# A change to a kernel

A Trainium2 kernel in Tile. Each change is traced through the code before it is run; then its result is given, and at the end why.

## The inputs

From the reference program:

~~~python
D_MODEL = 1024
BATCH = 1
SEQ = 1024
DEPTH = 1
DEC_BATCH = 1
DEC_SEQ = 64
PAST_LEN = 128
CHUNK = 64
Q_BLOCK = 128
A_HEADS = 4
A_HEAD_DIM = 128
A_WIDTH = A_HEADS * A_HEAD_DIM
B_HEADS = 4
B_HEAD_DIM = 64
B_WIDTH = B_HEADS * B_HEAD_DIM
C_GROUPS = 4
C_GROUP_DIM = 64
C_WIDTH = C_GROUPS * C_GROUP_DIM
POOL_WINDOWS = (2, 4, 8, 16)
POOL_STATE = 15
D_MIX = A_WIDTH + B_WIDTH + C_WIDTH
SPLIT_SIZES = (A_WIDTH, A_WIDTH, A_WIDTH, A_WIDTH, B_WIDTH, B_WIDTH, B_WIDTH, B_WIDTH, C_WIDTH, C_WIDTH)
D_IN = 4 * A_WIDTH + 4 * B_WIDTH + 2 * C_WIDTH
N_MEM = 256
X_HEADS = 4
X_HEAD_DIM = D_MODEL // X_HEADS
EPS = 1e-6
kernel_name = 'hybrid_stream_encoder_step'
F32 = jnp.float32
_drawn_inputs = setup_inputs
def setup_inputs(seed: int = 0) -> dict:
    key = jax.random.key(seed)
    ks = jax.random.split(key, 24)
    def nrm(k, shape, scale=1.0):
        return jax.random.normal(k, shape, F32) * scale
    def gain(k, shape, s=0.05):
        return 1.0 + s * jax.random.normal(k, shape, F32)
    return {
        'x_prompt': nrm(ks[0], (BATCH, SEQ, D_MODEL)),
        'x_sample': nrm(ks[1], (DEC_BATCH, DEC_SEQ, D_MODEL)),
        'mem_prompt': nrm(ks[2], (BATCH, N_MEM, D_MODEL)),
        'cache_sb_k': nrm(ks[3], (DEPTH, DEC_BATCH, PAST_LEN, B_HEADS, B_HEAD_DIM)),
        'cache_sb_v': nrm(ks[4], (DEPTH, DEC_BATCH, PAST_LEN, B_HEADS, B_HEAD_DIM)),
        'state_hgrn': nrm(ks[5], (DEPTH, DEC_BATCH, A_HEADS, A_HEAD_DIM, A_HEAD_DIM), 0.3),
        'state_pool': nrm(ks[6], (DEPTH, DEC_BATCH, POOL_STATE, C_WIDTH)),
        'cache_mem_k': nrm(ks[7], (DEPTH, DEC_BATCH, N_MEM, X_HEADS, X_HEAD_DIM)),
        'cache_mem_v': nrm(ks[8], (DEPTH, DEC_BATCH, N_MEM, X_HEADS, X_HEAD_DIM)),
        'norm_mix_pre': gain(ks[9], (DEPTH, D_MODEL)),
        'norm_mix_post': gain(ks[10], (DEPTH, D_MODEL)),
        'w_in': nrm(ks[11], (DEPTH, D_MODEL, D_IN), D_MODEL ** -0.5),
        'hgrn_lb_logits': nrm(ks[12], (DEPTH, A_WIDTH), 0.5),
        'hgrn_onorm_g': gain(ks[13], (DEPTH, A_WIDTH)),
        'w_pool': nrm(ks[14], (DEPTH, C_GROUPS, C_GROUP_DIM, C_GROUP_DIM), C_GROUP_DIM ** -0.5),
        'pool_scale': gain(ks[15], (DEPTH, C_WIDTH), 0.1),
        'w_out': nrm(ks[16], (DEPTH, D_MIX, D_MODEL), D_MIX ** -0.5),
        'norm_x_pre': gain(ks[17], (DEPTH, D_MODEL)),
        'norm_x_post': gain(ks[18], (DEPTH, D_MODEL)),
        'norm_mem': gain(ks[19], (DEPTH, D_MODEL)),
        'w_xq': nrm(ks[20], (DEPTH, D_MODEL, D_MODEL), D_MODEL ** -0.5),
        'w_xk': nrm(ks[21], (DEPTH, D_MODEL, D_MODEL), D_MODEL ** -0.5),
        'w_xv': nrm(ks[22], (DEPTH, D_MODEL, D_MODEL), D_MODEL ** -0.5),
        'w_xo': nrm(ks[23], (DEPTH, D_MODEL, D_MODEL), D_MODEL ** -0.5),
    }
def setup_inputs(seed=0):
    import zlib
    import numpy as np
    out = dict(_drawn_inputs(seed))
    spreads = {}
    factors = {'cache_sb_k': 3.301, 'state_hgrn': 7.858}
    for name, (base, spread) in spreads.items():
        noise = np.random.default_rng([zlib.crc32(name.encode()), seed]).standard_normal(out[name].shape)
        drawn = base * np.exp(spread * noise) if base else spread * noise
        out[name] = __import__('jax').numpy.asarray(drawn.astype(out[name].dtype))
    for name, factor in factors.items():
        out[name] = (out[name] * factor).astype(out[name].dtype)
    return out
~~~

## The kernel

This version passes the check below. Parts that the changes do not touch are left out, as marked.

~~~python
from contextlib import ExitStack
import concourse.bass as bass
import concourse.tile as tile
from concourse import mybir
from concourse.masks import make_identity
from concourse._compat import with_exitstack
F32 = mybir.dt.float32
F32R = mybir.dt.float32r
BF16 = mybir.dt.bfloat16
AF = mybir.ActivationFunctionType
ALU = mybir.AluOpType
AX = mybir.AxisListType
P = 128
D = 1024
KT = D // P
SEQ = 1024
SMP = 64
T = SEQ + SMP
NT = 9
NMEM = 256
EPS = 1e-6
QSCALE = 128 ** -0.5
NEG = -1e30
PIECES = ((0, 3), (3, 6), (6, 8))
CHUNKS = ((0, 384), (384, 384), (768, 320))
URGENT = 1500
TABLE = {AF.Exp: 0, AF.Sigmoid: 2, AF.Ln: 5, AF.Silu: 18}
LEVELS = (64, 32, 16, 8, 4, 2)
FINE = (16, 8, 4, 2)
KEYS = SEQ + P + SMP
XT = 5
WARM = 14
COL = dict(aq=0, af=512, ai=1024, ag=1536, bq=2048, bk=2304, bv=2560, bg=2816, cu=3072, cg=3328)
def _rows(i):
    return P if i < 8 else SMP
class Sched:
    class Task:
        def __init__(self, gen, name, slack=0.0):
            self.gen, self.name, self.dep, self.wait = gen, name, {}, None
            self.slack = slack
    def __init__(self):
        self.t = dict(PE=0.0, ACT=0.0, DVE=0.0, POOL=0.0)
        self.tasks, self.cur, self.done = [], None, {}
    def op(self, eng, cost):
        d = self.cur.dep if self.cur is not None else {}
        start = max([self.t[eng]] + [v for e, v in d.items() if e != eng])
        self.t[eng] = start + cost
        d[eng] = start + cost
        return d[eng]
    def fresh(self, **dep):
        self.cur.dep = dict(dep)
    def spawn(self, gen, name, slack=0.0):
        t = Sched.Task(gen, name, slack)
        t.dep = dict(self.cur.dep) if self.cur is not None else {}
        self.tasks.insert(len(self.tasks) - 1 if self.tasks else 0, t)
    def ready(self, t):
        if t.wait is not None:
            if t.wait not in self.done:
                return None
            return max([self.done[t.wait]] + [v for e, v in t.dep.items() if e != "PE"]) + t.slack
        return max([0.0] + [v for e, v in t.dep.items() if e != "PE"]) + t.slack
    def run(self, main):
        self.tasks.append(Sched.Task(main, "main"))
        while self.tasks:
            best, when = None, None
            for t in self.tasks:
                r = self.ready(t)
                if r is None:
                    continue
                if r <= self.t["PE"]:
                    best = t
                    break
# ... lines 73 to 75 left out
            if best.wait is not None:
                best.dep["EV"] = self.done[best.wait]
                best.wait = None
            self.cur = best
            try:
                best.wait = next(best.gen)
            except StopIteration:
                self.done[best.name] = max([0.0] + list(best.dep.values()))
                self.tasks.remove(best)
            self.cur = None
@with_exitstack
def hybrid_step(
    ctx: ExitStack,
    tc: tile.TileContext,
    x_prompt, x_sample, mem_prompt, cache_sb_k, cache_sb_v, state_hgrn, state_pool,
# ... lines 91 to 94 left out
):
    nc = tc.nc
    PE, ACT, DVE, POOL, SP = nc.tensor, nc.scalar, nc.vector, nc.gpsimd, nc.sync
    xp, xs = x_prompt[0], x_sample[0]
    def xrows(i):
        return xp[i * P:(i + 1) * P, :] if i < 8 else xs[:, :]
    def yrows(i):
        return y_prompt[0, i * P:(i + 1) * P, :] if i < 8 else y_sample[0]
    class TP:
        def __init__(self, name, side):
            self.cm = tc.tile_pool(name=name, bufs=1, side=side, reuse_waits="tile")
            self.p = self.cm.__enter__()
        def __call__(self, shape, dt, tag, bufs=1):
            return self.p.tile(shape, dt, tag=tag, name=tag, bufs=bufs)
        def close(self):
            self.cm.__exit__(None, None, None)
    const = TP("const", "left")
    keep = TP("keep", "left")
    wpool = TP("wpool", "right")
    ps = ctx.enter_context(tc.tile_pool(name="ps", bufs=1, space=bass.MemoryType.PSUM))
    dram = ctx.enter_context(tc.tile_pool(name="scratch", bufs=1, space=bass.MemoryType.DRAM))
    x1d = dram.tile([T, D], F32, name="x1d")
    mkd = dram.tile([D, NMEM], F32, name="mkd")
    mvd = dram.tile([NMEM, D], F32, name="mvd")
    sch = Sched()
    cur = {}
    def ps_mm():
        return ps.tile([P, 512], F32, tag="mm", name="mm", bufs=3)
    def ps_tp():
        return ps.tile([P, 512], F32, tag="tp", name="tp", bufs=2)
    def ps_hg():
        return ps.tile([P, 512], F32, tag="hg", name="hg", bufs=3)
    def free(ap):
        n = 1
        for d in ap.shape[1:]:
            n *= d
        return n
    def mm(out, lhsT, rhs, start, stop, cost=None):
        n, m = free(rhs), free(lhsT)
        if cost is None:
            if lhsT.dtype == F32:
                cost = 0.04 if m <= 32 and n <= 32 else max(0.125 if m <= 64 else 0.22, n / 600.0)
            else:
                cost = max(0.113 if m > 64 else 0.06, n / 2400.0 + 0.005)
        sch.op("PE", cost)
        PE.matmul(out, lhsT=lhsT, rhs=rhs, start=start, stop=stop, skip_group_check=True)
    def tr(out, in_, n):
        sch.op("PE", 0.11)
        PE.transpose(out, in_, ident[:n, :n])
    def act(out, in_, func, **kw):
        t = TABLE.get(func)
        sw = 1.3 if t is not None and t != cur.get("table") else 0.0
        if t is not None:
            cur["table"] = t
        sch.op("ACT", 0.2 + sw + free(in_) / 1200.0)
        ACT.activation(out, in_, func, **kw)
    def tt(out, a, b, op):
        sch.op("DVE", 0.07 + free(out) / 960.0)
        DVE.tensor_tensor(out=out, in0=a, in1=b, op=op)
    def stt(out, a, s, b, op0, op1):
        sch.op("DVE", 0.07 + free(out) / 960.0)
        DVE.scalar_tensor_tensor(out=out, in0=a, scalar=s, in1=b, op0=op0, op1=op1)
    def tsc(out, a, s, op):
        sch.op("DVE", 0.07 + free(out) / 1920.0)
        DVE.tensor_scalar(out=out, in0=a, scalar1=s, scalar2=None, op0=op)
    def copy(out, a):
        sch.op("DVE", 0.07 + free(out) / 960.0)
        DVE.tensor_copy(out, a)
    def sub(out, a, b):
        tt(out, a, b, ALU.subtract)
    def urgent():
        return tc.high_priority(offset=URGENT)
    with tc.high_priority(offset=10 * URGENT):
        ones = const([P, P], F32, "ones")
        DVE.memset(ones, 1.0)
        ident = const([P, P], F32, "ident")
        make_identity(nc, ident)
        mhalf = const([P, 4], F32, "mhalf")
        POOL.memset(mhalf, -0.5)
    def late_constants():
        identb = const([P, P], BF16, "identb")
        DVE.tensor_copy(identb, ident)
        negmask = const([P, P], BF16, "negmask")
        DVE.memset(negmask, 0.0)
        POOL.affine_select(out=negmask, in_=negmask, pattern=[[-1, P]], compare_op=ALU.is_gt,
                           fill=NEG, base=0, channel_multiplier=1)
        cur["masks"] = (identb, negmask)
        reset = const([P, 512], F32, "reset")
        DVE.memset(reset, 1.0)
        DVE.memset(reset.rearrange("p (c t) -> p c t", t=P)[:, :, 0:1], 0.0)
        blkmask = const([P, 4], F32, "blkmask")
        DVE.memset(blkmask, 0.0)
        for i in range(4):
            DVE.memset(blkmask[32 * i:32 * i + 32, i:i + 1], 1.0)
        fmask = const([P, 6, 32], F32, "fmask")
        DVE.memset(fmask, 0.0)
        for li, b in enumerate(FINE + (1,)):
            v = fmask[0:32, li, :].rearrange("p (n two b) -> p n two b", two=2, b=b)[:, :, 1, :]
            nb = 32 // (2 * b)
            DVE.memset(v, 1.0)
            POOL.affine_select(out=v, in_=v, pattern=[[-2 * b, nb], [0, b]], compare_op=ALU.is_ge,
                               fill=0.0, base=0, channel_multiplier=1)
            POOL.affine_select(out=v, in_=v, pattern=[[2 * b, nb], [0, b]], compare_op=ALU.is_ge,
                               fill=0.0, base=b - 1, channel_multiplier=-1)
        POOL.affine_select(out=fmask[0:32, 5, :], in_=fmask[0:32, 5, :], pattern=[[-1, 32]],
                           compare_op=ALU.not_equal, fill=QSCALE, base=0, channel_multiplier=1)
        for i in range(1, 4):
            POOL.dma_start(fmask[32 * i:32 * i + 32], fmask[0:32])
        invw = const([P, 2], F32, "invw")
        invcnt = const([P, 2, 16], F32, "invcnt")
        for ct in range(2):
            POOL.iota(invcnt[:, ct, :], pattern=[[1, 16]], base=1, channel_multiplier=0,
                      allow_small_or_imprecise_dtypes=True)
            for g in range(2):
                w = float(2 << (2 * ct + g))
                rs = slice(64 * g, 64 * g + 64)
                DVE.memset(invw[rs, ct:ct + 1], 1.0 / w)
                DVE.tensor_scalar(out=invcnt[rs, ct, :], in0=invcnt[rs, ct, :], scalar1=w, scalar2=None, op0=ALU.min)
        DVE.reciprocal(invcnt, invcnt)
        wpl = const([P, 2, P], F32, "wpl")
        DVE.memset(wpl, 0.0)
        for g in range(4):
            rs = slice(64 * (g % 2), 64 * (g % 2) + 64)
            POOL.dma_start(wpl[rs, g // 2, rs], w_pool[0, g])
        onorm = const([P, 4], F32, "onorm")
        POOL.dma_start(onorm, hgrn_onorm_g)
        pscale = const([P, 2], F32, "pscale")
        POOL.dma_start(pscale, pool_scale)
        cur["hgrn"] = (reset, fmask, blkmask, onorm)
        cur["pool"] = (invw, invcnt, wpl, pscale)
    C = keep([P, NT, KT, P], F32, "C")
    def load_gain(pool, src, tag="gain", bufs=1):
        t = pool([P, D], F32, tag, bufs)
        SP.dma_start(t, src[0:1, :].broadcast_to([P, D]))
        return t
    def wload(src):
        raw = wpool([P, KT, P], F32, "wraw", 2)
        SP.dma_start(raw, src)
        return raw
    def split(src, hi, lo):
        act(hi, src, AF.Copy)
        sub(lo, src, hi.bitcast(F32))
    def wblock(src, offset=None, parts=1):
        save, sch.cur = sch.cur, Sched.Task(None, "w")
        with tc.high_priority(offset=URGENT if offset is None else offset):
            raw = wpool([P, KT, P], F32, "wraw", 2)
            hi = wpool([P, KT, P], F32R, "whi", 2)
            lo = wpool([P, KT, P], F32R, "wlo", 2)
            n = KT // parts
            for i in range(parts):
                SP.dma_start(raw[:, i * n:i * n + n], src[:, i * n:i * n + n])
            for i in range(parts):
                split(raw[:, i * n:i * n + n], hi[:, i * n:i * n + n], lo[:, i * n:i * n + n])
        dep, sch.cur = sch.cur.dep, save
        return hi, lo, dict(dep)
    def small():
        return const([P, 8], F32, "small", 8)
    def warm(n):
        t, wz = ps_mm(), ones.bitcast(BF16)
        for _ in range(n):
            sch.op("PE", 0.2)
            PE.matmul(t[:, :256], lhsT=wz[:, :P], rhs=wz, start=True, stop=True, skip_group_check=True)
    def rstd_of(ms, n, w=1, more=None):
        r = small()
        sch.op("POOL", 0.6)
        if more is None:
            POOL.tensor_scalar(out=r[:n, :w], in0=ms, scalar1=EPS, scalar2=None, op0=ALU.add)
        else:
            POOL.tensor_scalar(out=r[:n, :w], in0=ms, scalar1=more, scalar2=EPS, op0=ALU.add, op1=ALU.add)
        POOL.tensor_tensor(out=r[:n, :w], in0=r[:n, :w], in1=mhalf[:n, :w], op=ALU.pow)
        return r
    def norm_rows(src, n, gain, hn, junk=None):
        ms = small()
        act((hn if junk is None else junk)[:n], src, AF.Square, scale=D ** -0.5, accum_out=ms[:n, 0:1])
        r = rstd_of(ms[:n, 0:1], n)
        stt(hn[:n], src, r[:n, 0:1], gain[:n], ALU.mult, ALU.mult)
    def transpose_split(hn, n, half, dhi, dlo, c0):
        pt = ps_tp().rearrange("p (k t) -> p k t", t=P)
        for k in range(4):
            kk = half * 4 + k
            tr(pt[:, k, :n], hn[:n, kk * P:(kk + 1) * P], n)
        ks = slice(half * 4, half * 4 + 4)
        split(pt[:, :, :n], dhi[:, ks, c0:c0 + n], dlo[:, ks, c0:c0 + n])
    def mm3(out, ops, every=0):
        n, cnt = len(ops), 0
        for i, (ahi, alo, bhi, blo) in enumerate(ops):
            mm(out, ahi, bhi, i == 0, False)
            mm(out, ahi, blo, False, False)
            mm(out, alo, bhi, False, i == n - 1)
            cnt += 3
            if every and cnt >= every and i < n - 1:
                cnt = 0
                yield None
    def run(gen):
        for _ in gen:
            pass
    def c_parts(t0, n):
        full = n // P
        out = [(t0 // P, 0, full, P)]
        if n % P:
            out.append((t0 // P + full, full * P, 1, n % P))
        return out
    def hgrn(h, st, hp, hgc):
        yield f"v{h}"
        logf, lnk, q, V = st["logf"], st["lnk"], st["q"], st["V"]
        reset, fmask, blkmask, onorm = hgc
        groups = [(0, 512, P, 0), (512, 512, P, 4), (SEQ, SMP, SMP, 8)]
        S0 = hp([P, P], F32, "S0", 1)
        SP.dma_start(S0, state_hgrn[0, 0, h])
        ctxs = {}
        def prep(gi):
# ... lines 306 to 308 left out
            def g(tag, bufs=1):
                return hp([P, 512], F32, tag, bufs)[:, :width]
            G = g("G", 2)
            sch.op("DVE", 0.07 + width / 480.0)
            DVE.tensor_tensor_scan(G, reset[:, :width], lf, 0.0, ALU.mult, ALU.add)
            M = g("M")
            sub(M, lk, G)
            Gc = G.rearrange("p (c t) -> p c t", t=csz)
            E = {}
            for b in LEVELS:
# ... lines 319 to 322 left out
                ev, gv, mv, qv = [x.rearrange("p (n two b) -> p n two b", two=2, b=b) for x in (e, G, M, qq)]
                ref = gv[:, :, 0, b - 1:b].broadcast_to([P, nb, b])
                tt(ev[:, :, 0, :], mv[:, :, 0, :], ref, ALU.add)
                tt(ev[:, :, 1, :], gv[:, :, 1, :], ref, ALU.subtract)
                act(e, e, AF.Exp)
                stt(ev[:, :, 1, :], ev[:, :, 1, :], QSCALE, qv[:, :, 1, :], ALU.mult, ALU.mult)
                E[b] = e
            k = g("k")
# ... lines 331 to 346 left out
        def pause(us):
            sch.cur.dep["EV"] = sch.t["PE"] + us
            yield None
        def pe1(gi):
# ... lines 351 to 354 left out
            AT = hp([P, 4, P], F32, "AT", 1)
# ... lines 356 to 397 left out
        def pe2a(gi, S):
# ... lines 399 to 405 left out
            for c in range(nch):
# ... lines 407 to 411 left out
                S = Sn
# ... lines 413 to 432 left out
        def pe3(gi):
            t0, width, csz, v0 = groups[gi]
            nch = width // csz
            o_sb = ctxs[gi]["o"]
            pT = ps_tp().rearrange("p (c t) -> p c t", t=P)
            for c in range(nch):
                tr(pT[:, c, :csz], o_sb[:csz, c, :], csz)
            i0 = t0 // P
            cs = C[:, i0:i0 + nch, h, :csz]
            stt(cs, pT[:, :nch, :csz], onorm[:, h:h + 1], cs, ALU.mult, ALU.mult)
# ... lines 443 to 468 left out
    def sb_all(ops, pool):
# ... lines 470 to 509 left out
        def weights_T(u):
# ... lines 511 to 513 left out
            for e in range(2):
                s = u["s"][e]
                pt = ps_tp()
                wT = pool([P, 4, P], F32, "wT", 4)
                for c in range(npc):
                    w = min(P, n - c * P)
                    tr(pt[:w, c * P:c * P + nq], s[:nq, c * P:c * P + w], nq)
                ptv = pt.rearrange("p (c t) -> p c t", t=P)
                if i < 8:
                    act(wT[:, :npc, :], ptv[:, :npc, :], AF.Copy)
                else:
                    act(wT[:, 0, :nq], ptv[:, 0, :nq], AF.Copy)
                    act(wT[:SMP, 1, :nq], ptv[:SMP, 1, :nq], AF.Copy)
                u["wT"].append(wT)
        def values(u):
            (qh, ql), (kh, kl), vb, cv = ops[u["pair"]]
            i, n, nq = u["i"], u["n"], _rows(u["i"])
            npc = (n + P - 1) // P
            po = ps_hg() if u["first"] else u["before"]["po"]
            u["po"] = po
            for c in range(npc):
                for e in range(2):
                    own = slice(64 * e, 64 * e + 64)
                    first, last = u["first"] and c == 0, u["last"] and c == npc - 1
                    if i < 8:
                        mm(po[own, :nq], vb[:, u["s0"] // P + c, own], u["wT"][e][:, c, :], first, last, 0.147)
                    elif c == 0:
                        mm(po[own, :nq], cv[:, own], u["wT"][e][:, 0, :nq], first, last, 0.1)
                    else:
                        mm(po[own, :nq], vb[:SMP, 8, own], u["wT"][e][:SMP, 1, :nq], first, last, 0.1)
            if u["last"]:
                cs = C[:, i, 4 + u["pair"], :nq]
                tt(cs, po[:, :nq], cs, ALU.mult)
                sch.done[("sb", u["pair"], i)] = sch.t["DVE"]
        nu = len(units)
        for k in range(nu + 2):
            if k < nu:
                if units[k]["pair"] == 1 and units[k - 1]["pair"] == 0:
                    yield "bv1"
                ready = dict(sch.cur.dep)
                scores(units[k])
            if 0 <= k - 2 < nu:
# ... lines 556 to 558 left out
            yield None
    def proj(wb, c, hT, every=6):
        t0, n = CHUNKS[c]
        o = ps_mm()
        hhi, hlo = hT[c]
        yield from mm3(o[:, :n], [(wb[0][:, k], wb[1][:, k], hhi[:, k, :n], hlo[:, k, :n]) for k in range(KT)], every)
        cur["o"] = o
    def gate_out(o, k, t0, n):
        for (i0, off, cnt, w) in c_parts(t0, n):
            act(C[:, i0:i0 + cnt, k, :w], o[:, off:off + cnt * w].rearrange("p (i t) -> p i t", t=w), AF.Silu)
    def token_major(src, dst):
        for i0 in range(0, NT, 4):
            pt = ps_tp().rearrange("p (c t) -> p c t", t=P)
            cn = min(NT, i0 + 4) - i0
            n = _rows(i0)
            for i in range(i0, i0 + cn):
                tr(pt[:n, i - i0, :], src[:, i * P:i * P + n], P)
            act(dst[:n, i0:i0 + cn, :], pt[:n, :cn, :], AF.Copy)
    def main():
        big = TP("hT", "left")
        hT = [(big([P, KT, n], F32R, f"hhi{c}"), big([P, KT, n], F32R, f"hlo{c}")) for c, (_, n) in enumerate(CHUNKS)]
        pool = TP("start", "right")
        names = [("mk", i) for i in range(KT)] + [("cu", 0), ("cu", 1)] + [("mv", i) for i in range(KT)]
        for h in range(4):
            names += [("af", h), ("aq", h), ("ai", h), ("ag", h)]
        names += [("cg", 0), ("cg", 1), ("bg", 0), ("bg", 1)]
        names += [("bq", 0), ("bk", 0), ("bv", 0), ("bq", 1), ("bk", 1), ("bv", 1)]
        wq = {}
        def prefetch(i):
            if i < len(names):
                kind, j = names[i]
                src = w_xk[j] if kind == "mk" else w_xv[j] if kind == "mv" else w_in[COL[kind] // P + j]
                wq[i] = wblock(src, 0 if i < 2 else None, 2 if i == 0 else 1)
        xts = {}
        tiles = [("mem", i) for i in range(2)] + [("x", i) for i in range(NT)]
        def load_tile(ti):
            if ti < len(tiles):
                kind, i = tiles[ti]
                xts[ti] = pool([P, D], F32, "xt", XT)
                n = P if kind == "mem" else _rows(i)
                SP.dma_start(xts[ti][:n], mem_prompt[0, i * P:(i + 1) * P, :] if kind == "mem" else xrows(i))
        def prep_all():
            sch.fresh()
            gT = pool([P, KT], F32, "gT")
            with urgent():
                pg = ps_hg()
                for k in range(KT):
                    mm(pg[:, k:k + 1], gmrow[:, k * P:(k + 1) * P], ones[0:1, 0:1], True, True)
                copy(gT, pg[:, :KT])
                for i in range(2):
                    warm(3 if i else 0)
                    for half in range(2):
                        pt = ps_tp().rearrange("p (k t) -> p k t", t=P)
                        for k in range(4):
                            kk = half * 4 + k
                            tr(pt[:, k], xts[i][:, kk * P:(kk + 1) * P], P)
                        ks, ts_ = slice(half * 4, half * 4 + 4), slice(i * P, (i + 1) * P)
                        if i == 0:
                            for k in range(4):
                                kk = half * 4 + k
                                act(mhi[:, kk, ts_], pt[:, k], AF.Copy, scale=gT[:, kk:kk + 1])
                                stt(mlo[:, kk, ts_], pt[:, k], gT[:, kk:kk + 1], mhi[:, kk, ts_].bitcast(F32),
                                    ALU.mult, ALU.subtract)
                        else:
                            xg = pool([P, 4, P], F32, "xg", 1)
                            tt(xg, pt, gT[:, ks].unsqueeze(2).broadcast_to([P, 4, P]), ALU.mult)
                            split(xg, mhi[:, ks, ts_], mlo[:, ks, ts_])
                warm(4)
            sch.done["mem"] = max(sch.cur.dep.values())
            yield None
            with urgent():
                pr = ps_tp()
                for i in range(2):
                    ms = small()
                    act(pool([P, D], BF16, "junk", 2), xts[i], AF.Square, scale=D ** -0.5, accum_out=ms[:, 0:1])
                    load_tile(i + XT)
                    r = rstd_of(ms[:, 0:1], P)
                    dg = pool([P, P], F32, "dg", 2)
                    tsc(dg, ident, r[:, 0:1], ALU.mult)
                    mm(pr[:, i * P:(i + 1) * P], ones, dg, True, True)
                act(rbm, pr[:, :NMEM], AF.Copy)
            sch.done["rbm"] = max(sch.cur.dep.values())
            for hf in range(2):
                cs = slice(hf * 512, hf * 512 + 512)
                pg = ps_hg()
                mm(pg, ones[32:33, :], g1row[:, cs], True, True)
                act(g1[:, cs], pg, AF.Copy)
            yield None
            for ti, (kind, i) in list(enumerate(tiles))[2:]:
                sch.fresh()
                n = _rows(i)
                x = xts[ti]
                norm_rows(x[:n], n, g1, x, pool([P, D], BF16, "junk", 2))
                yield None
                for half in range(2):
                    transpose_split(x, n, half, *hT[i // 3], (i % 3) * P)
                load_tile(ti + XT)
                if i == i // 3 * 3 + 2:
                    sch.done[("x", i // 3)] = max(sch.cur.dep.values())
                yield None
        mhi = pool([P, KT, NMEM], F32R, "mhi")
        mlo = pool([P, KT, NMEM], F32R, "mlo")
        rbm = pool([P, NMEM], F32, "rbm")
        g1 = pool([P, D], F32, "g1")
        rows = pool([33, D], F32, "rows")
        gmrow, g1row = rows[0:1], rows[32:33]
        with tc.high_priority(offset=10 * URGENT):
            ACT.dma_start(gmrow, norm_mem)
            ACT.dma_start(g1row, norm_mix_pre)
        load_tile(0)
        load_tile(1)
        prefetch(0)
        load_tile(2)
        prefetch(1)
        for i in range(3, XT):
            load_tile(i)
        warm(WARM)
        sch.spawn(prep_all(), "prep")
        pad = 16
        so = pad + SEQ + pad
        tot = so + SMP
        us = []
        def pooled(j, u):
            invw, invcnt, wpl, pscale = cur["pool"]
            for (c0, dst) in ((pad + SEQ - 15, p_pool), (so + SMP - 15, s_pool)):
                SP.dma_start(dst[j * P:(j + 1) * P, :], u[:, c0:c0 + 15])
            s1 = pool([P, tot], F32, "s1", 1)
            s2 = pool([P, tot], F32, "s2", 1)
            lo = 1
            tt(s1[:, lo:], u[:, lo:], u[:, lo - 1:tot - 1], ALU.add)
            a, b = s1, s2
            shift = 2
            nlev = 2 * j + 1
            for lev in range(nlev):
                lo += shift
                if lev == nlev - 1:
                    tt(b[64:P, lo:], a[64:P, lo:], a[64:P, lo - shift:tot - shift], ALU.add)
                    copy(b[0:64, lo:], a[0:64, lo:])
                else:
                    tt(b[:, lo:], a[:, lo:], a[:, lo - shift:tot - shift], ALU.add)
                a, b = b, a
                shift *= 2
            stt(b[:, 0:SEQ], a[:, pad:pad + SEQ], invw[:, j:j + 1], u[:, pad:pad + SEQ], ALU.mult, ALU.subtract)
            tt(b[:, 0:16], a[:, pad:pad + 16], invcnt[:, j, :], ALU.mult)
            sub(b[:, 0:16], b[:, 0:16], u[:, pad:pad + 16])
            stt(b[:, SEQ:T], a[:, so:so + SMP], invw[:, j:j + 1], u[:, so:so + SMP], ALU.mult, ALU.subtract)
            yield None
            for (t0, n) in CHUNKS:
                y = ps_hg()
                mm(y[:, :n], wpl[:, j, :], b[:, t0:t0 + n], True, True)
                for (i0, off, cnt, w) in c_parts(t0, n):
                    tsc(C[:, i0:i0 + cnt, 6 + j, :w],
                        y[:, off:off + cnt * w].rearrange("p (i t) -> p i t", t=w), pscale[:, j:j + 1], ALU.mult)
        def pool_all():
            yield from pooled(0, us[0])
            yield from pooled(1, us[1])
        st, sbops = {}, {}
        for bi, (kind, j) in enumerate(names):
            if (kind, j) == ("cu", 0):
                wbs = [wq.pop(bi), wq.pop(bi + 1)]
                for c, (t0, n) in enumerate(CHUNKS):
                    n1 = min(n, SEQ - t0)
                    for j in range(2):
                        sch.fresh(**wbs[j][2])
                        yield ("x", c)
                        yield from proj(wbs[j], c, hT)
                        with urgent():
                            copy(us[j][:, pad + t0:pad + t0 + n1], cur["o"][:, :n1])
                            if n1 < n:
                                copy(us[j][:, so:so + SMP], cur["o"][:, n1:n])
                    if c == 1:
                        prefetch(bi + 2)
                        prefetch(bi + 3)
                sch.spawn(pool_all(), "pool1")
            if kind == "cu":
                continue
            wb = wq.pop(bi)
            prefetch(bi + 2)
            if bi == 2:
                late_constants()
                for j2 in range(2):
                    u = pool([P, tot], F32, "u", 2)
                    DVE.memset(u[:, 0:pad], 0.0)
                    DVE.memset(u[:, pad + SEQ:pad + SEQ + 1], 0.0)
                    POOL.dma_start(u[:, so - 15:so], state_pool[j2 * P:(j2 + 1) * P, :])
                    us.append(u)
            sch.fresh(**wb[2])
            yield None
            if kind in ("mk", "mv"):
                if kind == "mv" and j >= 2:
                    yield f"mv{j - 2}"
                if (kind, j) == ("mk", 0):
                    yield "mem"
                o = ps_mm()
                yield from mm3(o[:, :NMEM], [(wb[0][:, k], wb[1][:, k], mhi[:, k, :], mlo[:, k, :])
                                             for k in range(KT)], 6)
                rs = slice(j * P, (j + 1) * P)
                raw = pool([P, NMEM], F32, "mraw", 2)
                yield "rbm"
                with urgent():
                    tt(raw, o[:, :NMEM], rbm, ALU.mult)
                if kind == "mk":
                    SP.dma_start(p_mem_k[rs, :], raw)
                    SP.dma_start(mkd[rs, :], raw)
                else:
                    def mv_out(raw, rs):
                        yield None
                        pt = ps_tp().rearrange("p (c t) -> p c t", t=P)
                        for mt in range(2):
                            tr(pt[:, mt, :], raw[:, mt * P:(mt + 1) * P], P)
                        tm = pool([P, 2, P], F32, "mtm", 2)
                        act(tm, pt[:, 0:2, :], AF.Copy)
                        SP.dma_start(p_mem_v[0, 0].rearrange("(i p) h d -> p i (h d)", p=P)[:, :, rs], tm)
                        SP.dma_start(mvd[:, rs].rearrange("(i p) c -> p i c", p=P), tm)
                    sch.spawn(mv_out(raw, rs), f"mv{j}")
                if (kind, j) == ("mv", KT - 1):
                    yield "prep"
                    yield "pool1"
# ... lines 777 to 780 left out
            if kind == "af":
                if j >= 2:
                    yield f"hgrn{j - 2}"
                L = pool([P, T], F32, "L", 2)
# ... lines 785 to 787 left out
            elif kind == "ai":
# ... lines 789 to 791 left out
                V = pool([P, NT, P], F32, "V", 1)
# ... lines 793 to 795 left out
            elif kind == "bk":
                kh = pool([P, KEYS], F32R, "kh", 2)
                kl = pool([P, KEYS], F32R, "kl", 2)
                ck = pool([P, P], F32, "ck", 1)
                SP.dma_start(ck, cache_sb_k[j * P:(j + 1) * P, :])
                split(ck, kh[:, SEQ:SEQ + P], kl[:, SEQ:SEQ + P])
                kr = pool([P, T], F32, "kr", 1)
            elif kind == "bv":
# ... lines 804 to 807 left out
            for c, (t0, n) in enumerate(CHUNKS):
                sch.fresh(**wb[2])
                yield ("x", c)
                sch.fresh(**wb[2])
                yield from proj(wb, c, hT)
                o = cur["o"]
                n1 = min(n, SEQ - t0)
                with urgent():
                    if kind == "af":
                        act(L[:, t0:t0 + n], o[:, :n], AF.Abs)
# ... lines 818 to 849 left out
                def v_tm(vT, V, j):
                    yield None
                    if j >= 1:
                        yield f"hgrn{j - 1}"
                    token_major(vT, V)
# ... lines 855 to 873 left out
                def bv_tm(vr, vb, j, ops):
                    yield None
                    token_major(vr, vb)
                    cs = slice(j * P, (j + 1) * P)
                    SP.dma_start(p_sb_v[0, 0].rearrange("(i p) h d -> p i (h d)", p=P)[:, :, cs], vb[:, 0:8, :])
                    SP.dma_start(s_sb_v[0, 0].rearrange("p h d -> p (h d)")[:, cs], vb[0:SMP, 8, :])
# ... lines 880 to 882 left out
                    def sb_task(pool):
                        yield "bv0"
                        yield from sb_all(sbops, pool)
                    sch.spawn(sb_task(pool), "sb")
        big.close()
        big = TP("wout", "left")
        def load_wide(src, tiles, blocks):
            save, sch.cur = sch.cur, Sched.Task(None, "w")
            hi, lo = tiles
            for i, cb in enumerate(blocks):
                with urgent():
                    raw = wload(src[cb])
                    cs = slice(i * P, (i + 1) * P)
                    act(hi[:, :, cs], raw, AF.Copy)
                    sub(lo[:, :, cs], raw, hi[:, :, cs].bitcast(F32))
            dep, sch.cur = dict(sch.cur.dep), save
            return dep
# ... lines 900 to 912 left out
            def prep_h2(hT):
                for i in range(NT):
                    n = _rows(i)
                    sch.fresh()
                    yield ("x1", i)
                    hn = wpool([P, D], F32, "wraw", 2)
                    norm_rows(C[:n, i].rearrange("p k t -> p (k t)"), n, g3, hn)
                    yield None
                    for half in range(2):
                        transpose_split(hn, n, half, hT[i // 3][0], hT[i // 3][1], (i % 3) * P)
                    if i % 3 == 2:
                        sch.done[("h2", i // 3)] = max(sch.cur.dep.values())
            sch.spawn(prep_h2(h2["hT"]), "h2", 2.0)
        def side(i, res):
            n = _rows(i)
            with urgent():
                ahi = wpool([P, KT, P], F32R, "whi", 2)
                alo = wpool([P, KT, P], F32R, "wlo", 2) if n == P else ahi[:, :, n:]
                split(C[:, i, :, :n], ahi[:, :, :n], alo)
                SP.dma_start(C[:n, i].rearrange("p k t -> p (k t)"), res)
            return ahi, alo, dict(sch.cur.dep)
# ... lines 934 to 996 left out
        def softmax_rows(sc, n):
            mx = small()
            sch.op("DVE", 0.07 + 256 / 960.0)
            DVE.tensor_reduce(out=mx[:n, 0:1], in_=sc, axis=AX.X, op=ALU.max, negate=True)
            e = xq([P, NMEM], F32, "e", 4)
            act(e[:n], sc, AF.Exp, bias=mx[:n, 0:1], accum_out=mx[:n, 1:2])
            sch.op("DVE", 0.07)
            DVE.reciprocal(mx[:n, 2:3], mx[:n, 1:2])
            tsc(e[:n], e[:n], mx[:n, 2:3], ALU.mult)
            return e
# ... lines 1007 to 1113 left out
_INS = ['x_prompt', 'x_sample', 'mem_prompt', 'cache_sb_k', 'cache_sb_v', 'state_hgrn', 'state_pool',
        'cache_mem_k', 'cache_mem_v', 'norm_mix_pre', 'norm_mix_post', 'w_in', 'hgrn_onorm_g',
        'w_pool', 'pool_scale', 'w_out', 'norm_x_pre', 'norm_x_post', 'norm_mem', 'w_xq', 'w_xk', 'w_xv', 'w_xo']
_OUTS = [((1, 1024, 1024), 'float32'), ((1, 64, 1024), 'float32'),
# ... lines 1118 to 1136 left out
def lay_out(i, a):
    import numpy as np
    if i in (2, 8):
        a = a.T.reshape(1, 1, a.shape[1], 4, 64)
    elif i in (5, 11):
        a = a.T.reshape(1, 1, 15, 256)
    elif i == 6:
        a = a.T.reshape(1, 1, NMEM, 4, 256)
    return np.ascontiguousarray(a)
def kernel(**inputs):
# ... lines 1147 to 1153 left out
    for name in _INS:
        a = lay_in(name, _np.asarray(inputs[name]))
        arrays[f"in_{name}_dram"] = a
        args.append(nc.dram_tensor(f"in_{name}_dram", a.shape, _mybir.dt.from_np(a.dtype), kind="ExternalInput").ap())
    for i, (shape, dtype) in enumerate(_OUTS):
        dt = _mybir.dt.from_np(_np.dtype(dtype))
        args.append(nc.dram_tensor(f"out_{i}_dram", shape, dt, kind="ExternalOutput").ap())
# ... lines 1161 to 1165 left out
~~~

## The check

Each version is built for the chip and then run in the instruction-level simulator with its race detector on. The run must end, and the outputs must be finite and agree with the reference within bounds. A version can fail by a data race, a semaphore race, a deadlock, NaN or inf, wrong values, a read of memory that it has not written, or a refusal by the build. The simulator fills memory that was never written with NaN and refuses most reads of bytes that still belong to an earlier tile. Tile gives a tile its slot at its first write; tiles of one tag take their slots in the order in which the code first writes them, while other ready work may be reordered; a deadlock over slots is found when the kernel is built. The race detector takes semaphore waits and drains, with what follows from them, as order. Queue order serves between TensorE's matmuls and transposes, except in the row-tile case below; on another engine it does not order a compute instruction's write after an earlier compute instruction's read, whatever the distance. It also counts as data races, when nothing orders them, two engines on one PSUM bank and 32-partition quadrant, reads included; two matmuls from different row tiles of one tiling mode into one bank and quadrant; and two Pool instructions in which different Q7 cores both read or both write the same 16 partitions, the cores being counted from each operand's start partition. A wait on an engine's compute instruction covers its earlier compute instructions. Most reads of SBUF or PSUM bytes last written under another tensor's name are refused, padding included.

## Change 1, to the kernel above

~~~diff
--- before.py
+++ after.py
@@ -137,7 +137,7 @@
             else:
                 cost = max(0.113 if m > 64 else 0.06, n / 2400.0 + 0.005)
         sch.op("PE", cost)
-        PE.matmul(out, lhsT=lhsT, rhs=rhs, start=start, stop=stop, skip_group_check=True)
+        cur['PE'] = PE.matmul(out, lhsT=lhsT, rhs=rhs, start=start, stop=stop, skip_group_check=True)
     def tr(out, in_, n):
         sch.op("PE", 0.11)
         PE.transpose(out, in_, ident[:n, :n])
@@ -147,10 +147,10 @@
         if t is not None:
             cur["table"] = t
         sch.op("ACT", 0.2 + sw + free(in_) / 1200.0)
-        ACT.activation(out, in_, func, **kw)
+        cur['ACT'] = ACT.activation(out, in_, func, **kw)
     def tt(out, a, b, op):
         sch.op("DVE", 0.07 + free(out) / 960.0)
-        DVE.tensor_tensor(out=out, in0=a, in1=b, op=op)
+        cur['DVE'] = DVE.tensor_tensor(out=out, in0=a, in1=b, op=op)
     def stt(out, a, s, b, op0, op1):
         sch.op("DVE", 0.07 + free(out) / 960.0)
         DVE.scalar_tensor_tensor(out=out, in0=a, scalar=s, in1=b, op0=op0, op1=op1)
@@ -171,9 +171,7 @@
         make_identity(nc, ident)
         mhalf = const([P, 4], F32, "mhalf")
         POOL.memset(mhalf, -0.5)
-    def late_constants():
         identb = const([P, P], BF16, "identb")
-        DVE.tensor_copy(identb, ident)
         negmask = const([P, P], BF16, "negmask")
         DVE.memset(negmask, 0.0)
         POOL.affine_select(out=negmask, in_=negmask, pattern=[[-1, P]], compare_op=ALU.is_gt,
@@ -198,8 +196,6 @@
                                fill=0.0, base=b - 1, channel_multiplier=-1)
         POOL.affine_select(out=fmask[0:32, 5, :], in_=fmask[0:32, 5, :], pattern=[[-1, 32]],
                            compare_op=ALU.not_equal, fill=QSCALE, base=0, channel_multiplier=1)
-        for i in range(1, 4):
-            POOL.dma_start(fmask[32 * i:32 * i + 32], fmask[0:32])
         invw = const([P, 2], F32, "invw")
         invcnt = const([P, 2, 16], F32, "invcnt")
         for ct in range(2):
@@ -209,10 +205,18 @@
                 w = float(2 << (2 * ct + g))
                 rs = slice(64 * g, 64 * g + 64)
                 DVE.memset(invw[rs, ct:ct + 1], 1.0 / w)
-                DVE.tensor_scalar(out=invcnt[rs, ct, :], in0=invcnt[rs, ct, :], scalar1=w, scalar2=None, op0=ALU.min)
-        DVE.reciprocal(invcnt, invcnt)
         wpl = const([P, 2, P], F32, "wpl")
         DVE.memset(wpl, 0.0)
+    def late_constants():
+        DVE.tensor_copy(identb, ident)
+        for ct in range(2):
+            for g in range(2):
+                rs = slice(64 * g, 64 * g + 64)
+                DVE.tensor_scalar(out=invcnt[rs, ct, :], in0=invcnt[rs, ct, :], scalar1=float(2 << (2 * ct + g)),
+                                  scalar2=None, op0=ALU.min)
+        DVE.reciprocal(invcnt, invcnt)
+        for i in range(1, 4):
+            POOL.dma_start(fmask[32 * i:32 * i + 32], fmask[0:32])
         for g in range(4):
             rs = slice(64 * (g % 2), 64 * (g % 2) + 64)
             POOL.dma_start(wpl[rs, g // 2, rs], w_pool[0, g])
@@ -234,17 +238,13 @@
     def split(src, hi, lo):
         act(hi, src, AF.Copy)
         sub(lo, src, hi.bitcast(F32))
-    def wblock(src, offset=None, parts=1):
+    def wblock(src, offset=None):
         save, sch.cur = sch.cur, Sched.Task(None, "w")
         with tc.high_priority(offset=URGENT if offset is None else offset):
-            raw = wpool([P, KT, P], F32, "wraw", 2)
+            raw = wload(src)
             hi = wpool([P, KT, P], F32R, "whi", 2)
             lo = wpool([P, KT, P], F32R, "wlo", 2)
-            n = KT // parts
-            for i in range(parts):
-                SP.dma_start(raw[:, i * n:i * n + n], src[:, i * n:i * n + n])
-            for i in range(parts):
-                split(raw[:, i * n:i * n + n], hi[:, i * n:i * n + n], lo[:, i * n:i * n + n])
+            split(raw, hi, lo)
         dep, sch.cur = sch.cur.dep, save
         return hi, lo, dict(dep)
     def small():
@@ -253,7 +253,7 @@
         t, wz = ps_mm(), ones.bitcast(BF16)
         for _ in range(n):
             sch.op("PE", 0.2)
-            PE.matmul(t[:, :256], lhsT=wz[:, :P], rhs=wz, start=True, stop=True, skip_group_check=True)
+            cur['PE'] = PE.matmul(t[:, :256], lhsT=wz[:, :P], rhs=wz, start=True, stop=True, skip_group_check=True)
     def rstd_of(ms, n, w=1, more=None):
         r = small()
         sch.op("POOL", 0.6)
@@ -583,12 +583,19 @@
             names += [("af", h), ("aq", h), ("ai", h), ("ag", h)]
         names += [("cg", 0), ("cg", 1), ("bg", 0), ("bg", 1)]
         names += [("bq", 0), ("bk", 0), ("bv", 0), ("bq", 1), ("bk", 1), ("bv", 1)]
-        wq = {}
+        wq, first = {}, []
         def prefetch(i):
             if i < len(names):
                 kind, j = names[i]
                 src = w_xk[j] if kind == "mk" else w_xv[j] if kind == "mv" else w_in[COL[kind] // P + j]
-                wq[i] = wblock(src, 0 if i < 2 else None, 2 if i == 0 else 1)
+                if i < 2:
+                    wq[i] = [wpool([P, KT, P], F32, "wraw", 2), wpool([P, KT, P], F32R, "whi", 2),
+                             wpool([P, KT, P], F32R, "wlo", 2), {}]
+                    first.append(wq[i])
+                    for ks in (slice(0, 4), slice(4, 8)):
+                        SP.dma_start(wq[i][0][:, ks], src[:, ks])
+                else:
+                    wq[i] = wblock(src)
         xts = {}
         tiles = [("mem", i) for i in range(2)] + [("x", i) for i in range(NT)]
         def load_tile(ti):
@@ -600,37 +607,59 @@
         def prep_all():
             sch.fresh()
             gT = pool([P, KT], F32, "gT")
-            with urgent():
+            def mem_T(i, half):
+                pt = ps_tp().rearrange("p (k t) -> p k t", t=P)
+                for k in range(4):
+                    kk = half * 4 + k
+                    tr(pt[:, k], xts[i][:, kk * P:(kk + 1) * P], P)
+                return pt
+            with urgent(), tc.manual_schedule(engines={PE.engine, ACT.engine, DVE.engine}):
+                warm(WARM)
                 pg = ps_hg()
                 for k in range(KT):
                     mm(pg[:, k:k + 1], gmrow[:, k * P:(k + 1) * P], ones[0:1, 0:1], True, True)
                 copy(gT, pg[:, :KT])
-                for i in range(2):
-                    warm(3 if i else 0)
-                    for half in range(2):
-                        pt = ps_tp().rearrange("p (k t) -> p k t", t=P)
-                        for k in range(4):
-                            kk = half * 4 + k
-                            tr(pt[:, k], xts[i][:, kk * P:(kk + 1) * P], P)
-                        ks, ts_ = slice(half * 4, half * 4 + 4), slice(i * P, (i + 1) * P)
-                        if i == 0:
-                            for k in range(4):
-                                kk = half * 4 + k
-                                act(mhi[:, kk, ts_], pt[:, k], AF.Copy, scale=gT[:, kk:kk + 1])
-                                stt(mlo[:, kk, ts_], pt[:, k], gT[:, kk:kk + 1], mhi[:, kk, ts_].bitcast(F32),
-                                    ALU.mult, ALU.subtract)
-                        else:
-                            xg = pool([P, 4, P], F32, "xg", 1)
-                            tt(xg, pt, gT[:, ks].unsqueeze(2).broadcast_to([P, 4, P]), ALU.mult)
-                            split(xg, mhi[:, ks, ts_], mlo[:, ks, ts_])
+                warm(2)
+                pts = [mem_T(0, 0), mem_T(0, 1)]
+                for half in range(2):
+                    for k in range(4):
+                        kk = half * 4 + k
+                        act(mhi[:, kk, 0:P], pts[half][:, k], AF.Copy, scale=gT[:, kk:kk + 1])
+                        stt(mlo[:, kk, 0:P], pts[half][:, k], gT[:, kk:kk + 1], mhi[:, kk, 0:P].bitcast(F32),
+                            ALU.mult, ALU.subtract)
                 warm(4)
+                pts = [mem_T(1, 0), mem_T(1, 1)]
+                warm(8)
+                xgs = []
+                for half in range(2):
+                    ks = slice(half * 4, half * 4 + 4)
+                    xg = g1.rearrange("p (k t) -> p k t", t=P)[:, ks]
+                    tt(xg, pts[half], gT[:, ks].unsqueeze(2).broadcast_to([P, 4, P]), ALU.mult)
+                    xgs.append(xg)
+                wraw, whi, wlo, _ = first[0]
+                act(whi[:, 0:4], wraw[:, 0:4], AF.Copy)
+                for half in range(2):
+                    ks = slice(half * 4, half * 4 + 4)
+                    act(mhi[:, ks, P:NMEM], xgs[half], AF.Copy)
+                    sub(mlo[:, ks, P:NMEM], xgs[half], mhi[:, ks, P:NMEM].bitcast(F32))
+                    if half == 0:
+                        act(whi[:, 4:8], wraw[:, 4:8], AF.Copy)
+                        sub(wlo[:, 0:4], wraw[:, 0:4], whi[:, 0:4].bitcast(F32))
+                sub(wlo[:, 4:8], wraw[:, 4:8], whi[:, 4:8].bitcast(F32))
+                last = [cur["PE"], cur["ACT"], cur["DVE"]]
+            def behind():
+                st = ExitStack()
+                return st
+            cur["behind"] = behind
             sch.done["mem"] = max(sch.cur.dep.values())
             yield None
-            with urgent():
+            with urgent(), behind():
+                split(*first[1][:3])
+                first[1][3].update(sch.cur.dep)
                 pr = ps_tp()
                 for i in range(2):
                     ms = small()
-                    act(pool([P, D], BF16, "junk", 2), xts[i], AF.Square, scale=D ** -0.5, accum_out=ms[:, 0:1])
+                    act(pool([P, D], BF16, "junk", 1), xts[i], AF.Square, scale=D ** -0.5, accum_out=ms[:, 0:1])
                     load_tile(i + XT)
                     r = rstd_of(ms[:, 0:1], P)
                     dg = pool([P, P], F32, "dg", 2)
@@ -638,17 +667,19 @@
                     mm(pr[:, i * P:(i + 1) * P], ones, dg, True, True)
                 act(rbm, pr[:, :NMEM], AF.Copy)
             sch.done["rbm"] = max(sch.cur.dep.values())
-            for hf in range(2):
-                cs = slice(hf * 512, hf * 512 + 512)
-                pg = ps_hg()
-                mm(pg, ones[32:33, :], g1row[:, cs], True, True)
-                act(g1[:, cs], pg, AF.Copy)
+            with behind():
+                for hf in range(2):
+                    cs = slice(hf * 512, hf * 512 + 512)
+                    pg = ps_hg()
+                    mm(pg, ones[32:33, :], g1row[:, cs], True, True)
+                    act(g1[:, cs], pg, AF.Copy)
             yield None
             for ti, (kind, i) in list(enumerate(tiles))[2:]:
                 sch.fresh()
                 n = _rows(i)
                 x = xts[ti]
-                norm_rows(x[:n], n, g1, x, pool([P, D], BF16, "junk", 2))
+                with behind():
+                    norm_rows(x[:n], n, g1, x, pool([P, D], BF16, "junk", 1))
                 yield None
                 for half in range(2):
                     transpose_split(x, n, half, *hT[i // 3], (i % 3) * P)
@@ -672,7 +703,6 @@
         prefetch(1)
         for i in range(3, XT):
             load_tile(i)
-        warm(WARM)
         sch.spawn(prep_all(), "prep")
         pad = 16
         so = pad + SEQ + pad
@@ -732,10 +762,11 @@
                 sch.spawn(pool_all(), "pool1")
             if kind == "cu":
                 continue
-            wb = wq.pop(bi)
+            wb = wq.pop(bi)[-3:]
             prefetch(bi + 2)
             if bi == 2:
-                late_constants()
+                with cur["behind"]():
+                    late_constants()
                 for j2 in range(2):
                     u = pool([P, tot], F32, "u", 2)
                     DVE.memset(u[:, 0:pad], 0.0)
~~~

### Trace

**Step 1, the hunks in order.**
- `mm`, `act`, `tt`, `warm`: the returned instruction is stored in `cur['PE']`, `cur['ACT']`, `cur['DVE']`.
- Constants: `identb`, `negmask`, `reset`, `blkmask`, `fmask`, `invw`, `invcnt`, `wpl` are made at the start under high priority. The `identb` copy, the `min` and reciprocal on `invcnt`, and the DMAs stay in `late_constants`.
- `wblock`: `parts` is gone; it uses `wload`, still tag `wraw` with 2 buffers.
- `prefetch`: for i < 2 it creates `wraw`, `whi`, `wlo` tiles (2 buffers each) and issues only the two half loads. The split is gone from there; the tiles go into `first`.
- `prep_all`: the memory work becomes a manual-order block on PE, ACT and DVE. It splits block 0; `xg` becomes a view of `g1`. Block 1 is split after the yield. `junk` drops to 1 buffer. `behind` returns an empty `ExitStack`.
- `main`: `warm(WARM)` moves into `prep_all`; `wq.pop(bi)[-3:]`; `late_constants` runs inside `cur["behind"]()`.

**Step 2, the constants.** Are all bytes written before being read? `identb` is allocated early and written by `DVE.tensor_copy(identb, ident)` in `late_constants`, which also stores `cur["masks"]`. `fmask` is zeroed whole, its rows 0 to 31 are built, and the three DMAs copy them to rows 32, 64 and 96. `invcnt` gets 1..16 from the iota on all 128 partitions, then four `min` operations cover two halves times two `ct`, then the reciprocal. The `w` values 2, 4, 8, 16 are unchanged. The names are now locals of the outer function, read through closures and never reassigned in `late_constants`. The values agree with before.

**Step 3, the tuple slice.** Does `[-3:]` deliver the right objects? For blocks 0 and 1 the list is `[raw, hi, lo, {}]`, giving `[hi, lo, {}]`. For a `wblock` result it is the same three items. The `cu` path pops entries 8 and 9 unsliced; these are `wblock` tuples, so `wbs[j][2]` is the dict. This matches `proj` and `sch.fresh(**wb[2])`.

**Step 4, does `cur["behind"]` exist in time?** It is set in the first segment of `prep_all`. Main reads it at bi = 2. At bi = 0 main yields `"mem"`, and `sch.done["mem"]` is set after `cur["behind"] = behind`. The name exists.

**Step 5, trace order of the first weight blocks.** Main runs as a generator. Before its first yield it does:
- `prefetch(0)`: tile R0 of `wraw`, two loads written. Tiles H0 and L0 are created, not written.
- `prefetch(1)`: tile R1, two loads written. H1 and L1 are created, not written.
- `sch.spawn(prep_all(), "prep")`: this only inserts a task; no line of `prep_all` runs.
- loop at bi = 0: `wb = wq.pop(bi)[-3:]`, then `prefetch(bi + 2)`, which is `prefetch(2)`, hence `wblock(src)`.
- only after that `sch.fresh(**wb[2])` and `yield None`.

So `wblock` for block 2 is emitted whole before any instruction of `prep_all`. Its instructions are the load of R2, `act(H2, R2)` and `sub(L2, R2, H2)`.

**Step 6, slots of `wraw`.** The tag has 2 slots. R0 and R1 take them by their loads. R2 is the third tile, so its load must wait until R0 or R1 is released. R0's readers are `act(whi[:, 0:4], wraw[:, 0:4])`, `act(whi[:, 4:8], ...)` and the two `sub` into `wlo`, all in `prep_all`. R1's readers are in `split(*first[1][:3])`, later still. A release depends on all accessors, so R2 needs at least R0's `act` into H0 to have run. Is that by itself a cycle? No: ready work may be reordered, and those readers could run ahead of block 2's work if nothing tied them to it.

**Step 7, slots of `whi`.** Is there such a tie? A tile gets its slot at the first write, not at the `tile()` call. H0 and H1 were created first, but the first write of the tag in the code is `act(H2, R2)` in step 5. H0's first write follows in `prep_all`, then H1's. Tiles of one tag are first written in code order: H2, H0, H1. So `act(H0, R0)` may not go before `act(H2, R2)`. The same holds for `wlo`: L2 before L0 before L1.

The chain is:
- load of R2 waits for the release of R0 or R1;
- release of R0 waits for `act(H0, R0)`, and release of R1 for `act(H1, R1)`;
- both wait, by order within tag `whi`, for `act(H2, R2)`;
- `act(H2, R2)` reads R2 and waits for its load.

This closes on itself. The second free `whi` slot does not help, since order and not count blocks H0. Priorities do not open it either.

**Step 8, was the cycle present before?** The old `wblock` emitted the split right after the loads. R0's readers and H0's first write therefore preceded block 2, and code order was H0, H1, H2. The removed split is what ordered them.

**Step 9, PSUM in the manual block.** `mem_T` makes four `tp` tiles over 2 slots. The third is first written after the first's readers `act` and `stt` appear in the code, and PE holds only the two `mem_T(1, ...)` behind them. Neither ACT nor DVE needs a later PE result to finish those readers. No further cycle arises here.

**Step 10, `g1` as scratch.** The tile is 1024 fp32 per partition; `ks` picks 512 per half. The `tt` writes each half before `act` and `sub` read it. The later `act(g1[:, cs], pg, ...)` overwrites the same tile, so the tracked write-after-read order covers it. Scratch use is safe.

**Step 11, space and `junk`.** `xg` (2 KiB) and one `junk` buffer (2 KiB) disappear; the constants have the same sizes. Space shrinks in the start pool. A single `junk` slot is written and never read, so each tile releases after its `act`.

**Step 12, weighing.** The left-out lines play no part in the chain: every link is printed. The finding is the slot cycle between `wraw` and `whi`, forced by `prefetch(2)` being traced before the splits of blocks 0 and 1. It is certain under the tag-order rule and met when the kernel is built, before any data fault could appear. The builder's treatment of `manual_schedule` is not visible, but it adds order and removes none. The forecast is a deadlock at build.

Verdict before the run: it deadlocks (chance of passing: 9 in 100).

### Result

The version deadlocked.

~~~text
DeadlockException: Deadlock detected!
Tile wraw_166 (needed by I-167, InstDMACopy from kernel.py::236) is waiting for a slot of tag 'wraw' (without tag= or offset=, a tile's tag is its name) of pool 'wpool' (bufs=2); all of that tag's slots are held by wraw_150, wraw_157.
Tile xt_365 (needed by I-366, InstDMACopy from kernel.py::606) is waiting for a slot of tag 'xt' (without tag= or offset=, a tile's tag is its name) of pool 'start' (bufs=5); all of that tag's slots are held by xt_155, xt_162, xt_164, xt_270, xt_281.
If the tiles on a line above must be live at the same time, raise bufs= for their tag or give some of them another tag.
  line 1192, in kernel: with _tile.TileContext(nc) as tc:
~~~

## Trying a fix

Step 7 found it: `wraw_150` and `wraw_157` are its R0 and R1, and `wraw_166` is R2. The `xt_365` line is likely secondary, behind the stalled manual block. A repair must trace both first splits before `prefetch(2)`; "rbm" is set only after them.

~~~diff
--- before.py
+++ after.py
@@ -705,4 +705,5 @@
             load_tile(i)
         sch.spawn(prep_all(), "prep")
+        yield "rbm"
         pad = 16
         so = pad + SEQ + pad
~~~

Main now stops until `prep_all` has traced its manual block and `split(*first[1][:3])`. The first writes of `whi` and `wlo` then come in the order of blocks 0, 1, 2, so R0 can be released without block 2. Nothing before "rbm" waits for main. Tile counts and space stay the same. The remaining risk is a fault in `manual_schedule` or the reused `g1` that the deadlock hid. Chance of passing: 82 in 100.

The patched version passed the check.

The run passed; the patched version was not run on a chip. It confirms that the new wait removes the cycle, not that the wait is the smallest. The patch cures the fault. The cause's "must trace both first splits before `prefetch(2)`" is too strong: block 0's split there, and block 1's before `prefetch(3)`, break the printed chain. Waiting for "rbm" puts block 2's `wblock` after both splits, where after the first would have been enough for block 2. The later `yield "mem"` is now redundant.

## Why change 1 failed

The deciding rule is the stated one for tags: tiles of one tag are first written in the order in which the code writes them, whatever the order of the `tile()` calls. The message prints only the `wraw` link; the order within `whi` and `wlo` follows from that rule and the code. Before the change, `wblock` emitted each split with its loads, so block 0's writes were traced before those of block 2.

On a chip. The build stops while the instructions are being ordered, so no program exists and nothing reaches a chip.

The trace in hindsight. The forecast before the run of change 1 was right; steps 5 to 7 decided it. The message does not print the `whi` order, which rests on the stated tag rule; the pass of the patched version, which changes only when main goes on, agrees with it. Step 2 says of `late_constants` "which also stores `cur["masks"]`"; that context line is left in the early constants block when `def late_constants()` moves below it, harmlessly. Step 9 says "PE holds only the two `mem_T(1, ...)` behind them"; `warm(4)` and `warm(8)` also follow the first pair. Its conclusion stands. The result settles step 12's doubt about `manual_schedule`: it did not remove the cycle.

To carry over. When a tile's first write is moved later in traced order, for example into a generator that runs later, check which other tiles of the same tag are now written earlier in traced order, and whether their loads need slots that only the moved code frees.
